# Two-layer hybrid attention and pooling encoder with dense and expert feed-forward

A Trainium2 kernel in raw Bass, and a series of changes to it. Each change is traced through the code, then its result is given.

Each layer normalises the tokens, mixes them by windowed attention and pooled window differences, and then applies a feed-forward block, which is dense in the first layer and routed to experts in the second. Weights arrive in a ring of `RING` = 3 loads, each used as two halves; the scalar engine writes a half's high part, the DVE subtracts to get the low part, and the tensor engine sums three products of the parts in PSUM. In `mixing`, eight fills produce the projections while eight attention groups pass through `pa`, `pb` and `pd`. Every engine runs its own instruction stream, and semaphores such as `hi_ready`, `split_ready`, `half_done`, `rms_post` and `pv_done` order them. On the scalar engine and the DVE the first seven expert items run in a runtime loop, followed by the eighth and then by a counted number of extra items.

## The inputs

The reference program's inputs, by name, type and shape:

~~~text
x: float32 [1, 256, 1024]
mix_norm_pre: float32 [2, 1024]
mix_norm_post: float32 [2, 1024]
ffn_norm_pre: float32 [2, 1024]
ffn_norm_post: float32 [2, 1024]
w_in: float32 [2, 1024, 2048]
pool_w: float32 [2, 4, 128, 128]
pool_scale: float32 [2, 512]
na_rpb: float32 [2, 16, 15, 31]
w_out: float32 [2, 1024, 1024]
dense_w_gate: float32 [1, 1024, 4096]
dense_w_up: float32 [1, 1024, 4096]
dense_w_down: float32 [1, 4096, 1024]
moe_router: float32 [1, 1024, 8]
moe_w_gate: float32 [1, 8, 1024, 3584]
moe_w_up: float32 [1, 8, 1024, 3584]
moe_w_down: float32 [1, 8, 3584, 1024]
~~~

## The kernel

This version passes the check below. Parts that the changes do not touch are left out, as marked.

~~~python
from contextlib import ExitStack
import concourse.bass as bass
from concourse import mybir
from concourse.alu_op_type import AluOpType as ALU
ACT = mybir.ActivationFunctionType
AX = mybir.AxisListType
F32 = mybir.dt.float32
F32R = mybir.dt.float32r
I32 = mybir.dt.int32
P = 128
D = 1024
DT = D // P
S = 256
NT = S // P
DEPTH = 2
C4 = 512
C2 = 256
HEADS = 16
HD = 32
ROWS, COLS = 4, 64
QC = 32
WIN = 40
WIN0 = 24
KWIN = 16
RPB_H, RPB_R = 15 * 31, 31
RW = 3 * RPB_H + 3 * RPB_R + (WIN - 1) + 8 + 1
MASKED = -1e30
EPS = 1e-6
POOL_PAD = 8
FE = 3584
DBLOCKS = 4096 // C4
EBLOCKS = FE // C4
NE = 8
CAP = 80
EXTRA = 2 * S // (CAP + 1)
ITEMS = NE + EXTRA
GROUPS = 8
RING = 3
STAGE = 3
MIX_LOADS = 6
DENSE_LOADS = 3 * DBLOCKS
PER_ITEM = 3 * EBLOCKS
# ... lines 43 to 49 left out
DENSE = ffn_order(DBLOCKS)
EXPERT = ffn_order(EBLOCKS)
EXPERT[-3:] = [EXPERT[-2], EXPERT[-3], EXPERT[-1]]
K_ID, K_TRI, K_ONE = 0, P, 2 * P
K_IOTA = 3 * P
K_MASK = K_IOTA + CAP
K_EDGE = K_MASK + 2 * WIN
K_LT = K_EDGE + 64
K_EPS = K_LT + 64
K_ALL = K_EPS + 1
def mixing_first_load(layer):
    return layer * (MIX_LOADS + DENSE_LOADS)
def hybrid_encoder(nc, x, mix_pre, mix_post, ffn_pre, ffn_post, w_in, pool_w, pool_scale, rpb,
                   w_out, d_gate, d_up, d_down, router, e_gate, e_up, e_down, consts, out):
    with ExitStack() as ctx:
        def sem(name):
            return ctx.enter_context(nc.semaphore(name))
        plan_top = [-(-nc.sbuf_base // 32) * 32]
        def sb(name, shape, dt=F32, over=None, skip=0):
            size = 4
            for n in shape[1:]:
                size *= n
            if over is None:
                at = plan_top[0]
                plan_top[0] += -(-size // 32) * 32
            else:
                at = addr[over] + skip
            addr[name] = at
            return nc.alloc_sbuf_tensor_at(name, shape, dt, offset=at)
# ... lines 79 to 100 left out
        prob = sb("prob", [P, 2, 4, ROWS, COLS])
        pt23 = sb("pt23", [P, 2, D])
        poolw = sb("poolw", [P, 4, P])
        ypT_lo = sb("ypT_lo", [P, 4, S], F32R)
        delta = sb("delta", [P, 4, S])
        negmax = sb("negmax", [P, 2, 4])
        sums = sb("sums", [P, 2, 4])
        rinv = sb("rinv", [P, 2, 4])
        router_hi = sb("router_hi", [P, DT, NE], F32R)
        router_lo = sb("router_lo", [P, DT, NE], F32R)
        rt = sb("rt", [P, 512])
        item_pos = sb("item_pos", [P, NT, ITEMS + 1])
        item_gate = sb("item_gate", [P, NT, ITEMS + 1])
        cur = sb("cur", [P, 2, NT])
        plan = sb("plan", [1, 8], I32)
        print("FREE", nc.sbuf_usable_end - plan_top[0])
        assert plan_top[0] <= nc.sbuf_usable_end
        pt01 = sb("pt01", [P, 2, D], over="hs")
        assert 4 * RW <= 4 * 2 * D
        rwords = (sb("rwords_a", [P, RW], over="pt23"),
                  sb("rwords_b", [P, RW], over="ypT_lo"))
        win_c = sb("win_c", [P, S + 2 * POOL_PAD], over="qT")
        win_d = sb("win_d", [P, S + 2 * POOL_PAD], over="qT", skip=2048)
        lgT = sb("lgT", [NE, S], over="win_a")
        ypT_hi = sb("ypT_hi", [P, 4, S], F32R, over="kT")
        yaT_hi = sb("yaT_hi", [P, 4, S], F32R, over="prob")
        yaT_lo = sb("yaT_lo", [P, 4, S], F32R, over="prob", skip=4 * 4 * S)
        dhid_hi = sb("dhid_hi", [P, 4, S], F32R, over="qT")
        dhid_lo = sb("dhid_lo", [P, 4, S], F32R, over="kT")
        dsilu = sb("dsilu", [P, 2, C4], over="vv")
        facc = sb("facc", [P, NT, D], over="bias")
# ... lines 132 to 141 left out
        ident = cst[:, K_ID:K_ID + P]
        tri = cst[:, K_TRI:K_TRI + P]
        ones = cst[:, K_ONE:K_ONE + P]
        iota = cst[:, K_IOTA:K_IOTA + CAP]
        mask = cst[:, K_MASK:K_MASK + 2 * WIN].rearrange("p (b j) -> p b j", b=2)
# ... lines 147 to 149 left out
        def query_order(ap):
            v = ap.rearrange("p (r b c) -> p r b c", b=2, r=ROWS)
            a = [list(d) for d in v.ap]
            return bass.AP(v.tensor, v.offset + QC - 1, a[:-1] + [[-1, QC]])
        def token_order(ap):
            v = ap.rearrange("p (n c) -> p n c", c=QC)
            a = [list(d) for d in v.ap]
            return bass.AP(v.tensor, v.offset + QC - 1, a[:-1] + [[-1, QC]])
        def pt(k):
            t = pt01 if k < 2 else pt23
            return t[:, k % 2, :].rearrange("p (k m q) -> p k m q", k=2, m=4)
        def columns_half(ap, c):
            return ap.rearrange("p (t n) -> p t n", t=DT)[:, :, c * C2:(c + 1) * C2]
# ... lines 163 to 174 left out
        def rows_first(seq):
            j = seq % (MIX_LOADS + DENSE_LOADS)
            return 4 <= j < MIX_LOADS or (j >= MIX_LOADS and DENSE[j - MIX_LOADS][0] == "down")
        pa, pb, pc, pd = (ctx.enter_context(nc.psum_tensor(n, [P, 2 * C4], F32)) for n in ("pa", "pb", "pc", "pd"))
# ... lines 179 to 268 left out
        def window_delta(eng, link, layer, g, bufs):
            w = 2 << g
            src, n = uT[:, g, :], S + 2 * POOL_PAD
            for k in range(g + 1):
                n -= 1 << k
                dst = bufs[k % 2]
                link(eng.tensor_tensor(dst[:, 0:n], src[:, 0:n], src[:, (1 << k):(1 << k) + n], ALU.add))
                src = dst
            at = POOL_PAD - w // 2
            mean = src[:, at:at + S]
            link(eng.tensor_scalar(mean, mean, 1.0 / w, None, ALU.mult))
            ends = bass.AP(src, mean.offset, [list(mean.ap[0]), [S - 8, 2], [1, 8]])
            link(eng.tensor_tensor(ends, ends, edge[:, g], ALU.mult))
            return eng.tensor_tensor(delta[:, g, :], mean, uT[:, g, POOL_PAD:POOL_PAD + S], ALU.subtract)
        MH = 2 * MOE0
        PH = 2 * PER_ITEM
# ... lines 285 to 297 left out
            def by_tile(w):
                return w.rearrange("(t p) n -> p t n", p=P)
# ... lines 300 to 341 left out
            def link(ins):
                steps[0] += 1
                ins.then_inc(pool_step, 1)
                pool.wait_ge(pool_step, steps[0])
# ... lines 346 to 376 left out
                def f(c, n):
                    return rt[:, c:c + n]
                def te(ap):
                    return ap.rearrange("p (t e) -> p t e", t=NT)
# ... lines 381 to 456 left out
        def _(pe):
            mm = pe.matmul
            def product(dst, still, moving, start, stop):
                mm(dst, still[0], moving[0], start=start, stop=False)
                mm(dst, still[0], moving[1], start=False, stop=False)
                return mm(dst, still[1], moving[0], start=False, stop=stop)
            def split_half(n, item=None):
                pe.wait_ge(split_ready, n + 1 if item is None else item * PH + n + 1)
                return w_hi[:, n % STAGE, :], w_lo[:, n % STAGE, :]
# ... lines 466 to 474 left out
            def mixing(layer):
                h0 = 2 * mixing_first_load(layer)
                def fill(f, part):
                    if part == 0 and f >= 2:
                        pe.wait_ge((fill_act, fill_dve)[f % 2], 4 * layer + f // 2)
                    parts = [w.rearrange("p (t n) -> p t n", t=DT) for w in split_half(h0 + f)]
                    dst = pc[:, (f % 2) * C4 + part * C2:(f % 2) * C4 + (part + 1) * C2]
                    for dt in range(DT):
                        if (f, part, dt) == (0, 0, 4):
                            pe.wait_ge(hT_ready, 4 * (2 * layer + 1))
                        tok = (hT_hi[:, dt, :], hT_lo[:, dt, :])
                        if f in (4, 5):
                            still = [a[:, part * P:(part + 1) * P] for a in tok]
                            moving = [w[:, dt, :] for w in parts]
                        else:
                            still = [w[:, dt, part * P:(part + 1) * P] for w in parts]
                            moving = tok
                        ins = product(dst, still, moving, dt == 0, dt == DT - 1)
                    if part == 1:
                        ins.then_inc(half_done, 1)
# ... lines 495 to 551 left out
                if layer == 0:
                    pe.wait_ge(rows_landed, 16)
                    pe.transpose(pb[:, 0:8], rows[:, :], ident[0:8, 0:8]).then_inc(cols_tp, 1)
                for f in range(4):
                    fill(f, 0)
# ... lines 557 to 588 left out
            def dense():
                h0 = 2 * MIX_LOADS
                for j, (what, b) in enumerate(DENSE):
                    for c in range(2):
                        parts = split_half(h0 + 2 * j + c)
                        if what == "down":
                            parts = [w.rearrange("p (t n) -> p t n", t=2) for w in parts]
                            pe.wait_ge(dhid_ready, 2 * b + c + 1)
                            for t in range(NT):
                                for f in range(2):
                                    still = [a[:, 2 * c + f, t * P:(t + 1) * P] for a in (dhid_hi, dhid_lo)]
                                    for n in range(2):
                                        ins = product((pa, pb)[t][:, n * C4:(n + 1) * C4], still,
                                                      [w[:, f, n * C4:(n + 1) * C4] for w in parts],
                                                      b == 0 and c == 0 and f == 0,
                                                      b == DBLOCKS - 1 and c == 1 and f == 1)
                                if (b, c, t) == (DBLOCKS - 1, 1, 0):
                                    ins.then_inc(tile0_done, 1)
# ... lines 607 to 618 left out
            def routing():
                pe.wait_ge(router_ready, 1)
                for dt in range(DT):
                    if dt == 4:
                        pe.wait_ge(hT_ready, 4 * 4)
                    for w in (router_hi, router_lo):
                        for part in (hT_hi, hT_lo):
                            ins = mm(pb[0:NE, 0:S], w[:, dt, :], part[:, dt, :], start=dt == 0 and w is router_hi
                                     and part is hT_hi, stop=dt == DT - 1 and w is router_lo and part is hT_lo)
                ins.then_inc(logits_done, 1)
                pe.wait_ge(lgT_ready, 1)
                for t in range(NT):
                    ins = pe.transpose(pa[:, t * NE:(t + 1) * NE], lgT[:, t * P:(t + 1) * P], ident[0:NE, 0:NE])
                ins.then_inc(logits_tp, 1)
                pe.wait_ge(sel_ready, 1)
                sel = rt[:, 16:32].rearrange("p (t e) -> p t e", t=NT)
                mm(pb[:, C4:C4 + NE], tri, sel[:, 0], start=True, stop=True)
                mm(pb[:, C4 + NE:C4 + 2 * NE], ones, sel[:, 0], start=True, stop=False)
                mm(pb[:, C4 + NE:C4 + 2 * NE], tri, sel[:, 1], start=False, stop=True).then_inc(count_done, 1)
                mm(pa[:, 2 * NE:3 * NE], ones, sel[:, 0], start=True, stop=False)
                mm(pa[:, 2 * NE:3 * NE], ones, sel[:, 1], start=False, stop=True).then_inc(count_done, 1)
            def gather(i):
                pe.wait_ge(pick_ready, i + 1)
                pe.wait_ge(facc_done, i * 4 + 4)
                for j in range(2):
                    for t in range(NT):
                        ins = mm(pa[0:CAP, j * C4:(j + 1) * C4], pick[:, t, :], hs[:, t, j * C4:(j + 1) * C4],
                                 start=t == 0, stop=t == NT - 1)
                ins.then_inc(gather_done, 1)
            def turn_tokens(i):
                pe.wait_ge(xnat_dve, i + 1)
                pe.wait_ge(xnat_act, i + 1)
                for dt in range(DT):
                    at = dt // 4 * C4 + dt % 4 * CAP
                    ins = pe.transpose(pa[:, at:at + CAP], xnat[0:CAP, dt * P:(dt + 1) * P], ident[0:CAP, 0:CAP])
                ins.then_inc(xT_tp, 1)
            def combine(i, t):
# ... lines 656 to 658 left out
                for j in range(2):
                    pe.wait_ge(facc_done, i * 4 + 4 + 2 * t + j - 1)
                    mm(pa[:, j * C4:(j + 1) * C4], spread[0:CAP, t * P:(t + 1) * P],
                       ynat[0:CAP, j * C4:(j + 1) * C4], start=True, stop=True).then_inc(comb_done, 1)
            def expert_pass(i):
                def turn_hidden(b):
# ... lines 665 to 667 left out
                    for f in range(4):
                        ins = pe.transpose(pb[:, f * CAP:(f + 1) * CAP], ehid[0:CAP, f * P:(f + 1) * P],
                                           ident[0:CAP, 0:CAP])
                    ins.then_inc(eT_tp, 1)
                pe.wait_ge(xT_ready, i + 1)
                for j, (what, b) in enumerate(EXPERT):
                    for c in range(2):
                        parts = split_half(MH + 2 * j + c, i)
                        if what == "down":
# ... lines 677 to 679 left out
                            for f in range(2):
                                still = [a[:, b % 2, 2 * c + f, :] for a in (eT_hi, eT_lo)]
                                for n in range(2):
                                    ins = product(pd[0:CAP, n * C4:(n + 1) * C4], still,
                                                  [w[:, f, n * C4:(n + 1) * C4] for w in parts],
                                                  b == 0 and c == 0 and f == 0,
                                                  b == EBLOCKS - 1 and c == 1 and f == 1)
                        else:
                            parts = [w.rearrange("p (t n) -> p t n", t=DT) for w in parts]
# ... lines 689 to 731 left out
        def _(act):
            counts = {"split": 0, "squares": 0}
            def split_to(n):
                while counts["split"] < n:
                    k = counts["split"]
                    seq, c = k // 2, k % 2
                    if k == 0:
                        act.wait_ge(half_landed, 16)
                    elif c == 0 or k == 1:
                        act.wait_ge(w_landed[seq % RING], 16 * (seq // RING + 1))
                    if k >= STAGE:
                        act.wait_ge(half_done, k - STAGE + 1)
                    src, hi, _ = halves(seq, rows_first(seq))[c]
                    act.activation(hi, src, ACT.Copy).then_inc(hi_ready, 1)
                    counts["split"] += 1
            def rms(dst, src, c):
                counts["squares"] += 1
                s = st[:, c:c + 1]
                act.activation(dst, src, ACT.Square, accum_out=s).then_inc(squares, 1)
                act.wait_ge(squares, counts["squares"])
                return act.activation(s, s, ACT.Sqrt, scale=1.0 / D, bias=cst[:, K_EPS:K_EPS + 1])
            def pre_norm(n):
                for t in range(NT):
                    if n == 0:
                        act.wait_ge(x_landed, 16)
                    else:
                        act.wait_ge(h_ready, 2 * (n - 1) + t + 1)
                    rms(hs[:, t, :], h[:, t, :], 2 * n + t).then_inc(rms_pre, 1)
                for t in range(NT):
                    for k in range(2):
                        act.wait_ge(hs_tp, 4 * n + 2 * t + k + 1)
                        act.activation(hT_hi[:, 4 * k:4 * k + 4, t * P:(t + 1) * P],
                                       (pc, pd)[t][:, k * C4:(k + 1) * C4].rearrange("p (a n) -> p a n", a=4),
                                       ACT.Copy).then_inc(hT_hi_ready, 1)
            def post_norm(n, value):
                act.preload_act_table(ACT.Sqrt)
                for t in range(NT):
                    if n == 3:
                        act.wait_ge(facc_done, value + 2 * t + 2)
                    elif t == 0:
                        act.wait_ge(tile0_done, n + 1)
                    else:
                        act.wait_ge(half_done, value)
                    if n == 1:
                        act.wait_ge(bias_part, 8 * DEPTH)
                    src = facc[:, t, :] if n == 3 else (pa, pb)[t][:, :]
                    rms(pt23[:, t, :], src, 8 + 2 * n + t).then_inc(rms_post, 1)
            def mixing(layer):
                h0 = 2 * mixing_first_load(layer)
                def fill_q():
                    act.wait_ge(half_done, h0 + 1)
                    for m in range(2):
                        dst = qT[:, m, :].rearrange("p (b r c) -> p r b c", b=2, r=ROWS)
                        ins = act.activation(dst, query_order(pc[:, m * S:(m + 1) * S]), ACT.Copy, scale=HD ** -0.5)
                    ins.then_inc(fill_act, 1)
                def fill(f, dst):
                    act.wait_ge(half_done, h0 + f + 1)
                    act.activation(dst, pc[:, 0:C4].rearrange("p (a n) -> p a n", a=2), ACT.Copy).then_inc(fill_act, 1)
                def exps(g):
                    b = g // 4
                    act.wait_ge(negmax_ready, GROUPS * layer + g + 1)
                    for m in range(4):
                        p = prob[:, g % 2, m, :, WIN0 * b:WIN0 * b + WIN]
                        ins = act.activation(p, p, ACT.Exp, bias=negmax[:, g % 2, m:m + 1],
                                             accum_out=sums[:, g % 2, m:m + 1])
                    ins.then_inc(exp_done, 1)
                def probs_out(g):
                    act.wait_ge(tp1_done, GROUPS * layer + g + 1)
                    if g >= 4:
                        act.wait_ge(pv_done, GROUPS * layer + g - 3)
                    act.activation(pt(g % 4)[:, 1], pb[:, C4:2 * C4].rearrange("p (m q) -> p m q", m=4),
                                   ACT.Copy).then_inc(pt_act, 1)
                split_to(h0 + 3)
                act.preload_act_table(ACT.Exp)
                fill_q()
                split_to(h0 + 5)
                fill(2, kT[:, 0:2, :])
                split_to(h0 + 6)
                for g in range(GROUPS):
                    exps(g)
                    if g:
                        probs_out(g - 1)
                    if g == 1:
                        fill(4, vv[:, :, 0:C2])
                    if g == 5:
                        fill(6, uT[:, 0:2, POOL_PAD:POOL_PAD + S])
                    if g % 2:
                        split_to(h0 + 7 + g // 2)
                probs_out(7)
                for b in range(2):
                    act.wait_ge(pv_done, GROUPS * layer + 4 * (b + 1))
                    dst = yaT_hi[:, :, :].rearrange("p e (r c) -> p (e r) c", r=ROWS)[:, :, QC * b:QC * (b + 1)]
                    act.activation(dst, token_order(pd[:, b * C4:(b + 1) * C4]), ACT.Copy).then_inc(yaT_hi_ready, 1)
                split_to(h0 + 11)
                if layer:
                    act.wait_ge(router_landed, 16)
                    act.activation(router_hi[:, :, :], router_sb[:, :, :], ACT.Copy).then_inc(router_hi_ready, 1)
                else:
                    act.wait_ge(cols_ready, 1)
                act.wait_ge(pmix_done, layer + 1)
                for g in range(4):
                    c = 4 * layer + g
                    ins = act.activation(ypT_hi[:, g, :], pc[:, g * S:(g + 1) * S], ACT.Copy, scale=cols[:, c:c + 1])
                ins.then_inc(ypT_hi_ready, 1)
                split_to(h0 + 14 if layer == 0 else h0 + 12)
            def dense():
                h0 = 2 * MIX_LOADS
                for j, (what, b) in enumerate(DENSE):
                    for c in range(2):
                        k = h0 + 2 * j + c
                        split_to(k + 3)
                        if what == "gate":
                            act.wait_ge(half_done, k + 1)
# ... lines 845 to 848 left out
                        elif what == "up":
                            act.wait_ge(dprod_ready, 2 * b + c + 1)
                            act.activation(dhid_hi[:, 2 * c:2 * c + 2, :],
                                           dsilu[:, c, :].rearrange("p (f n) -> p f n", f=2), ACT.Copy).then_inc(
                                dhid_hi_ready, 1)
            def expert_split(i, k):
                seq, c = MOE0 + k // 2, k % 2
                if c == 0:
                    act.wait_ge(w_landed[seq % RING], i * (16 * PER_ITEM // RING) + 16 * (seq // RING + 1))
                act.wait_ge(half_done, i * PH + MH + k - STAGE + 1)
                src, hi, _ = halves(seq, EXPERT[k // 2][0] == "down")[c]
                act.activation(hi, src, ACT.Copy).then_inc(hi_ready, 1)
            def tokens_in(i):
                act.wait_ge(half_done, i * PH + MH - 4)
                act.wait_ge(xT_tp, i + 1)
                act.activation(xT_hi[:, :, :].rearrange("p (b t) n -> p b (t n)", b=2),
                               pa[:, :].rearrange("p (b n) -> p b n", b=2)[:, :, 0:4 * CAP], ACT.Copy).then_inc(
                    xT_hi_ready, 1)
            def tokens_gathered(i):
                act.wait_ge(gather_done, i + 1)
                act.activation(xnat[0:CAP, C4:2 * C4], pa[0:CAP, C4:2 * C4], ACT.Copy).then_inc(xnat_act, 1)
            def expert_pass(i, first, last):
                ahead = [first]
# ... lines 872 to 882 left out
                for j, (what, b) in enumerate(EXPERT):
                    for c in range(2):
# ... lines 885 to 895 left out
                        if (what, b, c) == ("up", 0, 1):
                            act.wait_ge(spread_tp, i + 1)
                            act.activation(spread[0:CAP, :], pb[0:CAP, C4:C4 + S], ACT.Copy).then_inc(spread_ready, 1)
                        if (what, b, c) == ("down", 2, 1):
                            tokens_gathered(i + 1)
# ... lines 901 to 920 left out
            act.wait_ge(lshift_ready, 1)
            act.activation(rt[:, 48:64], rt[:, 32:48], ACT.Exp).then_inc(lexp_done, 1)
            act.preload_act_table(ACT.Silu)
            expert_split(0, 2)
# ... lines 925 to 936 left out
        def _(dve):
            counts = {"step": 0, "split": 0}
            def link(ins):
                counts["step"] += 1
                ins.then_inc(dve_step, 1)
                dve.wait_ge(dve_step, counts["step"])
            def split_to(n):
                while counts["split"] < n:
                    k = counts["split"]
                    dve.wait_ge(hi_ready, k + 1)
                    src, hi, lo = halves(k // 2, rows_first(k // 2))[k % 2]
                    dve.tensor_tensor(lo, src, hi.bitcast(F32), ALU.subtract).then_inc(split_ready, 1)
                    counts["split"] += 1
            def rms_inverse(c):
                link(dve.reciprocal(st[:, c:c + 1], st[:, c:c + 1]))
            def pre_norm(n):
                dve.wait_ge(gpre_landed, 16 * (n + 1))
                for t in range(NT):
                    dve.wait_ge(rms_pre, 2 * n + t + 1)
                    rms_inverse(2 * n + t)
                    dve.scalar_tensor_tensor(out=hs[:, t, :], in0=h[:, t, :], scalar=st[:, 2 * n + t:2 * n + t + 1],
                                             in1=gpre[:, :], op0=ALU.mult, op1=ALU.mult).then_inc(hs_ready, 1)
                for t in range(NT):
                    for k in range(2):
                        dve.wait_ge(hT_hi_ready, 4 * n + 2 * t + k + 1)
                        part = (slice(None), slice(4 * k, 4 * k + 4), slice(t * P, (t + 1) * P))
                        dve.tensor_tensor(hT_lo[part],
                                          (pc, pd)[t][:, k * C4:(k + 1) * C4].rearrange("p (a n) -> p a n", a=4),
                                          hT_hi[part].bitcast(F32), ALU.subtract).then_inc(hT_ready, 1)
            def post_norm(n, value):
                dve.wait_ge(gpost_landed, 16 * (n + 1))
                for t in range(NT):
                    if n == 3:
                        dve.wait_ge(facc_done, value + 2 * t + 2)
                    elif t == 0:
                        dve.wait_ge(tile0_done, n + 1)
                    else:
                        dve.wait_ge(half_done, value)
                    if n < 3:
                        dve.wait_ge(squares, 4 * n + 3 + t)
                    src = facc[:, t, :] if n == 3 else (pa, pb)[t][:, :]
                    link(dve.tensor_tensor(hs[:, t, :], src, gpost[:, :], ALU.mult))
                    dve.wait_ge(rms_post, 2 * n + t + 1)
                    rms_inverse(8 + 2 * n + t)
                    dve.scalar_tensor_tensor(out=h[:, t, :], in0=hs[:, t, :], scalar=st[:, 8 + 2 * n + t:9 + 2 * n + t],
                                             in1=h[:, t, :], op0=ALU.mult, op1=ALU.add).then_inc(h_ready, 1)
            def mixing(layer):
                h0 = 2 * mixing_first_load(layer)
                def fill_q():
                    dve.wait_ge(half_done, h0 + 2)
                    for m in range(2, 4):
                        dst = qT[:, m, :].rearrange("p (b r c) -> p r b c", b=2, r=ROWS)
                        ins = dve.tensor_scalar(dst, query_order(pc[:, m * S:(m + 1) * S]), HD ** -0.5, None, ALU.mult)
                    ins.then_inc(fill_dve, 1)
                def fill(f, dst):
                    dve.wait_ge(half_done, h0 + f + 1)
                    dve.tensor_copy(dst, pc[:, C4:2 * C4].rearrange("p (a n) -> p a n", a=2)).then_inc(fill_dve, 1)
                def add_bias(g):
                    b, rho = g // 4, g % 4
                    if g == 0:
                        dve.wait_ge(bias_part, 8 * (layer + 1))
                    if g >= 2:
                        dve.wait_ge(tp1_done, GROUPS * layer + g - 1)
                    if g % 4 < 2:
                        c = WIN if b == 0 else 0
                        dve.memset(prob[:, g % 2, :, :, c:c + COLS - WIN].rearrange("p m i j -> p (m i) j"), 0.0)
                    dve.wait_ge(qk_done, GROUPS * layer + g + 1)
                    win = prob[:, g % 2, :, :, WIN0 * b:WIN0 * b + WIN]
                    sc = pa[:, :].rearrange("p (m n) -> p m n", m=4)[:, :, 0:ROWS * WIN].rearrange(
                        "p m (i j) -> p m i j", i=ROWS)
                    bs = bias[:, :].rearrange("p (m r b i j) -> p m r b i j", m=4, r=4, b=2, i=ROWS)[:, :, rho, b]
                    dve.tensor_tensor(win, sc, bs, ALU.add).then_inc(scored, 1)
                    dve.wait_ge(scored, GROUPS * layer + g + 1)
                    nm = negmax[:, g % 2, :]
                    link(dve.tensor_reduce(nm, win, AX.XY, ALU.max))
                    dve.tensor_scalar(nm, nm, -1.0, None, ALU.mult).then_inc(negmax_ready, 1)
                def normalise(g):
                    win = prob[:, g % 2, :, :, WIN0 * (g // 4):WIN0 * (g // 4) + WIN]
                    r = rinv[:, g % 2, :]
                    dve.wait_ge(exp_done, GROUPS * layer + g + 1)
                    link(dve.reciprocal(r, sums[:, g % 2, :]))
                    for m in range(4):
                        ins = dve.tensor_scalar(win[:, m], win[:, m], r[:, m:m + 1], None, ALU.mult)
                    ins.then_inc(prob_ready, 1)
                def probs_out(g):
                    dve.wait_ge(tp0_done, GROUPS * layer + g + 1)
                    if g >= 4:
                        dve.wait_ge(pv_done, GROUPS * layer + g - 3)
                    dve.tensor_copy(pt(g % 4)[:, 0], pb[:, 0:C4].rearrange("p (m q) -> p m q", m=4)).then_inc(
                        pt_dve, 1)
                split_to(h0 + 3)
                if layer == 0:
                    dve.wait_ge(cols_tp, 1)
                    dve.tensor_copy(cols[:, :], pb[:, 0:8]).then_inc(cols_ready, 1)
                split_to(h0 + 4)
                fill_q()
                split_to(h0 + 6)
                fill(3, kT[:, 2:4, :])
                for g in range(GROUPS):
                    add_bias(g)
                    if g:
                        probs_out(g - 1)
                    if g % 2 == 0 and g:
                        split_to(h0 + 6 + g // 2)
                    normalise(g)
                    if g == 3:
                        fill(5, vv[:, :, C2:C4])
                fill(7, uT[:, 2:4, POOL_PAD:POOL_PAD + S])
                probs_out(7)
                for b in range(2):
                    dve.wait_ge(yaT_hi_ready, 2 * layer + b + 1)
                    cut = [a[:, :, :].rearrange("p e (r c) -> p (e r) c", r=ROWS)[:, :, QC * b:QC * (b + 1)]
                           for a in (yaT_lo, yaT_hi)]
                    dve.tensor_tensor(cut[0], token_order(pd[:, b * C4:(b + 1) * C4]), cut[1].bitcast(F32),
                                      ALU.subtract).then_inc(yaT_ready, 1)
                split_to(h0 + 10)
                dve.wait_ge(fill_dve, 4 * layer + 4)
                window_delta(dve, link, layer, 3, (win_c, win_d)).then_inc(delta_dve_ready, 1)
                split_to(h0 + 11)
                if layer:
                    dve.wait_ge(router_hi_ready, 1)
                    dve.tensor_tensor(router_lo[:, :, :], router_sb[:, :, :], router_hi[:, :, :].bitcast(F32),
                                      ALU.subtract).then_inc(router_ready, 1)
                dve.wait_ge(ypT_hi_ready, layer + 1)
                for g in range(4):
                    c = 4 * layer + g
                    ins = dve.scalar_tensor_tensor(out=ypT_lo[:, g, :], in0=pc[:, g * S:(g + 1) * S],
                                                   scalar=cols[:, c:c + 1], in1=ypT_hi[:, g, :].bitcast(F32),
                                                   op0=ALU.mult, op1=ALU.subtract)
                ins.then_inc(ypT_ready, 1)
                split_to(h0 + 14 if layer == 0 else h0 + 12)
            def dense():
                h0 = 2 * MIX_LOADS
                for j, (what, b) in enumerate(DENSE):
                    for c in range(2):
                        k = h0 + 2 * j + c
                        split_to(k + 3)
                        if what == "up":
                            dve.wait_ge(half_done, k + 1)
# ... lines 1076 to 1082 left out
            def routing():
                def f(c, n):
                    return rt[:, c:c + n]
                def te(ap):
                    return ap.rearrange("p (t e) -> p t e", t=NT)
                lg, sel, sh, ex = f(0, 16), f(16, 16), f(32, 16), f(48, 16)
                m1, den = f(64, 2), f(66, 2)
                gates, pos, cnt = f(80, 16), f(96, 16), f(112, 8)
                big = f(256, 128).rearrange("p (t e f) -> p t e f", t=NT, e=NE)
                big2 = f(384, 128).rearrange("p (t e f) -> p t e f", t=NT, e=NE)
                rank = f(224, 16)
                dve.wait_ge(logits_done, 1)
                dve.tensor_copy(lgT[:, :], pb[0:NE, 0:S]).then_inc(lgT_ready, 1)
                dve.wait_ge(logits_tp, 1)
                link(dve.tensor_copy(lg, pa[:, 0:16]))
                other = te(lg).unsqueeze(2).broadcast_to([P, NT, NE, NE])
                own = te(lg).unsqueeze(3).broadcast_to([P, NT, NE, NE])
                lower = before.unsqueeze(1).broadcast_to([P, NT, NE, NE])
                dve.tensor_tensor(big, other, own, ALU.is_gt)
                link(dve.tensor_tensor(big2, other, own, ALU.is_equal))
                for t in range(NT):
                    ins = dve.tensor_tensor(big2[:, t], big2[:, t], before, ALU.mult)
                link(ins)
                link(dve.tensor_tensor(f(256, 128), f(256, 128), f(384, 128), ALU.add))
                dve.tensor_reduce(te(rank), big, AX.X, ALU.add)
                link(dve.tensor_reduce(m1, te(lg), AX.X, ALU.max))
                dve.tensor_scalar(sel, rank, 1.5, None, ALU.is_lt).then_inc(sel_ready, 1)
                dve.tensor_tensor(te(sh), te(lg), m1.unsqueeze(2).broadcast_to([P, NT, NE]),
                                  ALU.subtract).then_inc(lshift_ready, 1)
                dve.wait_ge(sel_ready, 1)
                dve.wait_ge(lexp_done, 1)
                link(dve.tensor_tensor(ex, ex, sel, ALU.mult))
                link(dve.tensor_reduce(den, te(ex), AX.X, ALU.add))
                link(dve.reciprocal(den, den))
                link(dve.tensor_tensor(te(gates), te(ex), den.unsqueeze(2).broadcast_to([P, NT, NE]), ALU.mult))
                dve.wait_ge(count_done, 1)
                link(dve.scalar_tensor_tensor(out=pos, in0=pb[:, C4:C4 + 16], scalar=1.0, in1=sel,
                                              op0=ALU.add, op1=ALU.mult))
                link(dve.tensor_scalar(pos, pos, -1.0, None, ALU.add))
                dve.tensor_copy(item_pos[:, :, 0:NE], te(pos))
                dve.wait_ge(count_done, 2)
                dve.tensor_copy(cnt, pa[:, 16:24])
                dve.tensor_copy(item_gate[:, :, 0:NE], te(gates)).then_inc(slots_ready, 1)
                dve.wait_ge(slots_ready, 1)
                make_picks(0)
            def expert_split(i, k):
                seq, c = MOE0 + k // 2, k % 2
                dve.wait_ge(hi_ready, i * PH + MH + k + 1)
                src, hi, lo = halves(seq, EXPERT[k // 2][0] == "down")[c]
                dve.tensor_tensor(lo, src, hi.bitcast(F32), ALU.subtract).then_inc(split_ready, 1)
            def make_picks(i):
                at = bass.ds(i, 1)
                dve.tensor_copy(cur[:, 0, :], item_pos[:, :, at].rearrange("p t i -> p (t i)"))
                dve.tensor_copy(cur[:, 1, :], item_gate[:, :, at].rearrange("p t i -> p (t i)")).then_inc(cur_ready, 1)
                dve.wait_ge(cur_ready, i + 1)
                for t in range(NT):
                    dve.tensor_scalar(pick[:, t, :], iota, cur[:, 0, t:t + 1], None, ALU.is_equal)
                    ins = dve.tensor_scalar(gpick[:, t, :], iota, cur[:, 0, t:t + 1], cur[:, 1, t:t + 1],
                                            ALU.is_equal, ALU.mult)
                ins.then_inc(pick_ready, 1)
            def tokens_gathered(i):
                dve.wait_ge(gather_done, i + 1)
                dve.tensor_copy(xnat[0:CAP, 0:C4], pa[0:CAP, 0:C4]).then_inc(xnat_dve, 1)
            def tokens_in(i):
                dve.wait_ge(xT_hi_ready, i + 1)
                dve.tensor_tensor(xT_lo[:, :, :].rearrange("p (b t) n -> p b (t n)", b=2),
                                  pa[:, :].rearrange("p (b n) -> p b n", b=2)[:, :, 0:4 * CAP],
                                  xT_hi[:, :, :].rearrange("p (b t) n -> p b (t n)", b=2).bitcast(F32),
                                  ALU.subtract).then_inc(xT_ready, 1)
            def combined(i, t):
                for j in range(2):
                    q = facc[:, t, j * C4:(j + 1) * C4]
                    dve.wait_ge(comb_done, i * 4 + 2 * t + j + 1)
                    dve.wait_ge(facc_done, i * 4 + 2 * t + j + 1)
                    dve.tensor_tensor(q, q, pa[:, j * C4:(j + 1) * C4], ALU.add).then_inc(facc_done, 1)
            def expert_pass(i, first, last):
                ahead = [first]
                def split_until(k):
                    while ahead[0] < min(k, last):
                        if ahead[0] < PH:
                            expert_split(i, ahead[0])
                        else:
                            expert_split(i + 1, ahead[0] - PH)
                        ahead[0] += 1
                def hidden_turned(b):
                    dve.wait_ge(eT_hi_ready, i * EBLOCKS + b + 1)
                    dve.tensor_tensor(eT_lo[:, b % 2].rearrange("p f n -> p (f n)"), pb[:, 0:4 * CAP],
                                      eT_hi[:, b % 2].rearrange("p f n -> p (f n)").bitcast(F32),
                                      ALU.subtract).then_inc(eT_ready, 1)
                for j, (what, b) in enumerate(EXPERT):
                    for c in range(2):
                        k = 2 * j + c
                        split_until(k + 3)
                        if what == "gate" and c == 0 and b:
                            hidden_turned(b - 1)
                        if (what, b, c) == ("down", EBLOCKS - 2, 0):
# ... lines 1179 to 1181 left out
                        if (what, b, c) == ("up", 0, 0):
                            combined(i, 1)
                        if what == "up" and c == 1:
                            dve.wait_ge(half_done, i * PH + MH + k + 1)
                            dve.wait_ge(esilu_ready, i * EBLOCKS + b + 1)
# ... lines 1187 to 1193 left out
                        if (what, b, c) == ("up", EBLOCKS - 1, 1):
                            tokens_in(i + 1)
                dve.wait_ge(half_done, i * PH + MH + PH)
                dve.tensor_copy(ynat[0:CAP, 0:C4], pd[0:CAP, 0:C4]).then_inc(ynat_dve, 1)
                split_until(PH + 3)
            pre_norm(0)
            mixing(0)
            post_norm(0, 2 * MIX_LOADS)
            pre_norm(1)
            dense()
            post_norm(1, 2 * (MIX_LOADS + DENSE_LOADS))
            pre_norm(2)
            mixing(1)
            post_norm(2, MH)
            pre_norm(3)
            expert_split(0, 0)
            routing()
            expert_split(0, 1)
            expert_split(0, 2)
            tokens_gathered(0)
            tokens_in(0)
            with dve.Fori(0, NE - 1) as i:
                expert_pass(i, 3, PH + 3)
            dve.wait_ge(plan_ready, 1)
            expert_pass(NE - 1, 3, PH)
            extra = dve.value_load(plan[0:1, 7:8], min_val=0, max_val=EXTRA)
            with dve.Fori(0, EXTRA) as n:
                with dve.If(n < extra):
                    expert_pass(n + NE, 0, PH)
            for t in range(NT):
                combined(extra + NE, t)
            post_norm(3, extra * 4 + 4 * NE + 4)
_INS = ['x', 'mix_norm_pre', 'mix_norm_post', 'ffn_norm_pre', 'ffn_norm_post', 'w_in', 'pool_w', 'pool_scale',
# ... lines 1227 to 1250 left out
def kernel(**inputs):
    import numpy as np
    import concourse.bacc as bacc
    from concourse.bass_utils import run_bass_kernel_spmd
    nc = bacc.Bacc("TRN2", target_bir_lowering=False, num_devices=1)
    arrays, args = {}, []
    for name in _INS:
        a = np.ascontiguousarray(inputs[name])
        arrays[f"in_{name}"] = a
        args.append(nc.dram_tensor(f"in_{name}", a.shape, mybir.dt.from_np(a.dtype), kind="ExternalInput").ap())
    consts = shape_constants()
    arrays["in_consts"] = consts
    args.append(nc.dram_tensor("in_consts", consts.shape, F32, kind="ExternalInput").ap())
    args.append(nc.dram_tensor("out", (1, S, D), F32, kind="ExternalOutput").ap())
# ... lines 1265 to 1268 left out
~~~

## The check

Each version is built for the chip and then run in the instruction-level simulator with its race detector on. The run must end, and the outputs must be finite and agree with the reference within bounds. A version can fail by a data race (a PSUM bank conflict among them), a semaphore race, a deadlock, NaN or inf, wrong values, a read of memory that it has not written, or a refusal by the build. The simulator fills memory that was never written with NaN and refuses most reads of bytes that still belong to an earlier tile.

## Change 1, to the kernel above

~~~diff
--- before.py
+++ after.py
@@ -801,8 +801,8 @@
                         act.wait_ge(pv_done, GROUPS * layer + g - 3)
                     act.activation(pt(g % 4)[:, 1], pb[:, C4:2 * C4].rearrange("p (m q) -> p m q", m=4),
                                    ACT.Copy).then_inc(pt_act, 1)
+                act.preload_act_table(ACT.Exp)
                 split_to(h0 + 3)
-                act.preload_act_table(ACT.Exp)
                 fill_q()
                 split_to(h0 + 5)
                 fill(2, kT[:, 0:2, :])
@@ -819,10 +819,11 @@
                         split_to(h0 + 7 + g // 2)
                 probs_out(7)
                 for b in range(2):
+                    if b:
+                        split_to(h0 + 11)
                     act.wait_ge(pv_done, GROUPS * layer + 4 * (b + 1))
                     dst = yaT_hi[:, :, :].rearrange("p e (r c) -> p (e r) c", r=ROWS)[:, :, QC * b:QC * (b + 1)]
                     act.activation(dst, token_order(pd[:, b * C4:(b + 1) * C4]), ACT.Copy).then_inc(yaT_hi_ready, 1)
-                split_to(h0 + 11)
                 if layer:
                     act.wait_ge(router_landed, 16)
                     act.activation(router_hi[:, :, :], router_sb[:, :, :], ACT.Copy).then_inc(router_hi_ready, 1)
~~~

In `mixing` on the scalar engine, the change moves `preload_act_table(ACT.Exp)` ahead of `split_to(h0 + 3)` and moves `split_to(h0 + 11)` between the two `yaT_hi` copies. Two things are to be checked: whether the `w_landed` and `half_done` counts that `split_to(h0 + 11)` awaits can arrive before the second `yaT_hi_ready` increment, and whether every activation up to `exps` finds its function in the loaded table.

`h0` is 0 or 60, and in the group loop `split_to(h0 + 7 + g // 2)` reaches h0+10 at g = 7. The moved call therefore splits one half, k = h0+10, with c = 0 of the layer's load 5. It awaits `half_done` h0+8 and ring slot 2 at 32 in layer 0 or 192 in layer 1. The DVE's `fill(7, ...)` awaits the same `half_done` h0+8 before the DVE's first wait on `yaT_hi_ready` in that layer, in the only printed line that waits on that semaphore, so the eight fills need neither copy. Slot 2 last held load 2, halves h0+4 and h0+5. Both engines have split these by the end of `split_to(h0 + 6)` before the group loop, and `half_done` h0+6 has seen them multiplied. The target `w_hi` stage 1 held half h0+7, finished at h0+8.

From the preload to `exps`, the activations in `split_to`, `fill_q` and `fill(2, ...)` are all `ACT.Copy`. The Trainium skill's page "ScalarE: Activation LUTs" puts copy in every table set. `exps` then finds `Exp` in the preloaded set.

Verdict: it passes the check.

Result: the version passed the check.

## Change 2, to the kernel above

This one passes the check and is taken as given; a later change starts from it.

~~~diff
--- before.py
+++ after.py
@@ -113,7 +113,6 @@
         item_gate = sb("item_gate", [P, NT, ITEMS + 1])
         cur = sb("cur", [P, 2, NT])
         plan = sb("plan", [1, 8], I32)
-        print("FREE", nc.sbuf_usable_end - plan_top[0])
         assert plan_top[0] <= nc.sbuf_usable_end
         pt01 = sb("pt01", [P, 2, D], over="hs")
         assert 4 * RW <= 4 * 2 * D
~~~

## Change 3, on top of change 2

This one passes the check and is taken as given; later changes start from it.

~~~diff
--- before.py
+++ after.py
@@ -633,9 +633,9 @@
                 sel = rt[:, 16:32].rearrange("p (t e) -> p t e", t=NT)
                 mm(pb[:, C4:C4 + NE], tri, sel[:, 0], start=True, stop=True)
                 mm(pb[:, C4 + NE:C4 + 2 * NE], ones, sel[:, 0], start=True, stop=False)
-                mm(pb[:, C4 + NE:C4 + 2 * NE], tri, sel[:, 1], start=False, stop=True).then_inc(count_done, 1)
-                mm(pa[:, 2 * NE:3 * NE], ones, sel[:, 0], start=True, stop=False)
-                mm(pa[:, 2 * NE:3 * NE], ones, sel[:, 1], start=False, stop=True).then_inc(count_done, 1)
+                mm(pb[:, C4 + NE:C4 + 2 * NE], tri, sel[:, 1], start=False, stop=True)
+                mm(pb[:, C4 + 2 * NE:C4 + 3 * NE], ones, sel[:, 0], start=True, stop=False)
+                mm(pb[:, C4 + 2 * NE:C4 + 3 * NE], ones, sel[:, 1], start=False, stop=True).then_inc(count_done, 1)
             def gather(i):
                 pe.wait_ge(pick_ready, i + 1)
                 pe.wait_ge(facc_done, i * 4 + 4)
@@ -1035,11 +1035,11 @@
                     add_bias(g)
                     if g:
                         probs_out(g - 1)
-                    if g % 2 == 0 and g:
-                        split_to(h0 + 6 + g // 2)
                     normalise(g)
                     if g == 3:
                         fill(5, vv[:, :, C2:C4])
+                    if g % 2 and g < 7:
+                        split_to(h0 + 7 + g // 2)
                 fill(7, uT[:, 2:4, POOL_PAD:POOL_PAD + S])
                 probs_out(7)
                 for b in range(2):
@@ -1048,7 +1048,8 @@
                            for a in (yaT_lo, yaT_hi)]
                     dve.tensor_tensor(cut[0], token_order(pd[:, b * C4:(b + 1) * C4]), cut[1].bitcast(F32),
                                       ALU.subtract).then_inc(yaT_ready, 1)
-                split_to(h0 + 10)
+                    if b == 0:
+                        split_to(h0 + 10)
                 dve.wait_ge(fill_dve, 4 * layer + 4)
                 window_delta(dve, link, layer, 3, (win_c, win_d)).then_inc(delta_dve_ready, 1)
                 split_to(h0 + 11)
@@ -1115,12 +1116,11 @@
                 link(dve.reciprocal(den, den))
                 link(dve.tensor_tensor(te(gates), te(ex), den.unsqueeze(2).broadcast_to([P, NT, NE]), ALU.mult))
                 dve.wait_ge(count_done, 1)
+                dve.tensor_copy(cnt, pb[:, C4 + 16:C4 + 24])
                 link(dve.scalar_tensor_tensor(out=pos, in0=pb[:, C4:C4 + 16], scalar=1.0, in1=sel,
                                               op0=ALU.add, op1=ALU.mult))
                 link(dve.tensor_scalar(pos, pos, -1.0, None, ALU.add))
                 dve.tensor_copy(item_pos[:, :, 0:NE], te(pos))
-                dve.wait_ge(count_done, 2)
-                dve.tensor_copy(cnt, pa[:, 16:24])
                 dve.tensor_copy(item_gate[:, :, 0:NE], te(gates)).then_inc(slots_ready, 1)
                 dve.wait_ge(slots_ready, 1)
                 make_picks(0)
@@ -1205,9 +1205,9 @@
             mixing(1)
             post_norm(2, MH)
             pre_norm(3)
-            expert_split(0, 0)
+            for k in range(2):
+                expert_split(0, k)
             routing()
-            expert_split(0, 1)
             expert_split(0, 2)
             tokens_gathered(0)
             tokens_in(0)
~~~

## Change 4, on top of change 3

~~~diff
--- before.py
+++ after.py
@@ -971,8 +971,6 @@
                         dve.wait_ge(tile0_done, n + 1)
                     else:
                         dve.wait_ge(half_done, value)
-                    if n < 3:
-                        dve.wait_ge(squares, 4 * n + 3 + t)
                     src = facc[:, t, :] if n == 3 else (pa, pb)[t][:, :]
                     link(dve.tensor_tensor(hs[:, t, :], src, gpost[:, :], ALU.mult))
                     dve.wait_ge(rms_post, 2 * n + t + 1)
~~~

The change removes the DVE's wait on `squares` in `post_norm`, which preceded its multiply of `pa` or `pb` by `gpost` for the first three norms. Two things are to be checked: whether the DVE's read of `pa` or `pb` stays apart in time from the scalar engine's `ACT.Square` read of the same banks, and whether `rms_post` alone orders the DVE's use of `st`.

`rms` adds one to `squares` per call, and each norm calls it twice. `pre_norm(0)` brings the count to 2, and the `ACT.Square` of `pa` in the first post norm makes it 3. The deleted wait asked for `4 * n + 3 + t`, which is 3 at n = 0, t = 0, so it held the multiply until that read had finished. In front of the multiply there now stand `gpost_landed`, which concerns the gain, and `dve.wait_ge(tile0_done, n + 1)`. The scalar engine's read follows `act.wait_ge(tile0_done, n + 1)`. One increment releases both engines, and each reads 1024 columns of `pa` on 128 partitions, the same two banks. `link` counts only DVE steps. The Trainium skill's page "PSUM — Partial Sum Buffer" counts simultaneous reads of one bank and quadrant by two engines as a collision that can return wrong data.

`rms_post` is incremented by the `ACT.Sqrt` that writes `st`, and `rms_inverse` follows that wait, so `st` is ordered. The wait stands after the multiply, however, and leaves the two reads of `pa` racing.

Verdict: it fails with a data race.

Result: the version failed with a data race.

~~~text
PsumBankConflict: PSUM bank conflict (core 0): Activation READ(pa) and the earlier DVE READ(pa) both use PSUM bank 0, partitions 0-31, and nothing orders them: the earlier instruction is DVE instruction #118 and engine Activation is only synchronized with DVE instructions through #115. Two engines may not access one 2048-byte PSUM bank within the same 32-partition quadrant at the same time, reads included and whether or not their bytes overlap (here partitions 0-127 on DVE and 0-127 on Activation): the bank is one single-ported RAM per partition and the hardware does not arbitrate. On trn2 the NEFF runs to completion and NRT reports TRAINIUM_NC_ERROR_TYPE_PSUM_COLLISION (NRT_EXEC_COMPLETED_WITH_ERR, code 1004), a colliding read can return corrupted data and a colliding Activation or DVE write is mostly dropped; measured for every pairing of a PE write, an Activation read or write and a DVE read or write in one block, clean across quadrants and across banks. Order the two with a semaphore wait, or put them on different banks. (neuron-cc's scheduler fences such pairs, in a pass concourse does not run; Tile serializes the accesses to each PSUM bank.)
[cut]
~~~

## Change 5, on top of change 3

~~~diff
--- before.py
+++ after.py
@@ -800,8 +800,8 @@
                         act.wait_ge(pv_done, GROUPS * layer + g - 3)
                     act.activation(pt(g % 4)[:, 1], pb[:, C4:2 * C4].rearrange("p (m q) -> p m q", m=4),
                                    ACT.Copy).then_inc(pt_act, 1)
+                act.preload_act_table(ACT.Exp)
                 split_to(h0 + 3)
-                act.preload_act_table(ACT.Exp)
                 fill_q()
                 split_to(h0 + 5)
                 fill(2, kT[:, 0:2, :])
@@ -818,6 +818,8 @@
                         split_to(h0 + 7 + g // 2)
                 probs_out(7)
                 for b in range(2):
+                    if b:
+                        split_to(h0 + 11)
                     act.wait_ge(pv_done, GROUPS * layer + 4 * (b + 1))
                     dst = yaT_hi[:, :, :].rearrange("p e (r c) -> p (e r) c", r=ROWS)[:, :, QC * b:QC * (b + 1)]
                     act.activation(dst, token_order(pd[:, b * C4:(b + 1) * C4]), ACT.Copy).then_inc(yaT_hi_ready, 1)
~~~

In the scalar engine's `mixing`, the change puts the `Exp` table preload before `split_to(h0 + 3)` and adds `split_to(h0 + 11)` before the second `yaT_hi` copy, keeping the later call. Two things are to be checked: whether the `w_landed` and `half_done` counts the added split awaits can arrive before the second `yaT_hi_ready`, and whether the kept `split_to(h0 + 11)` leaves each half split exactly once.

At g = 7 the group loop's `split_to(h0 + 7 + g // 2)` has split everything below h0+10, so the added call handles k = h0+10 alone: load 5 of the layer, c = 0. Its waits are `half_done` h0+8 and ring slot 2 at 32 (layer 0) or 192 (layer 1). `fill(7, ...)` on the DVE also needs h0+8 and precedes the DVE's first wait on `yaT_hi_ready` in that layer. Fill 7 itself asks for `split_ready` h0+8, met by the DVE's split at g = 3, and `fill_dve` `4 * layer + 3`, met by `fill_q`, `fill(3, ...)` and `fill(5, ...)`. Ring slot 2 held halves h0+4 and h0+5, split on both engines before the loop and multiplied by `half_done` h0+6. No printed line makes any of these waits depend on the second copy.

`split_to` loops on `counts["split"] < n`. The added call leaves the count at h0+11, so the kept call runs zero trips, and the closing call resumes at k = h0+11. `hi_ready` gains one per half. The moved preload is followed by `ACT.Copy` activations before `exps`, and copy is in every table set.

Verdict: it passes the check.

Result: the version passed the check.
